# A change to a kernel

A Trainium2 kernel in raw Bass. Each change is traced through the code before it is run; then its result is given, and at the end why.

## The inputs

From the reference program:

~~~python
D_MODEL = 1024
BATCH = 1
SEQ = 2048
DEPTH = 1
DEC_BATCH = 1
DEC_SEQ = 32
PAST_LEN = 1024
CHUNK = 64
MIX_WIDTH = D_MODEL
D_POOL = MIX_WIDTH // 2
POOL_WINDOWS = (2, 4, 8, 16)
POOL_GROUPS = len(POOL_WINDOWS)
POOL_GC = D_POOL // POOL_GROUPS
POOL_HIST = max(POOL_WINDOWS) - 1
D_ATTN = MIX_WIDTH - D_POOL
HEAD_DIM = 64
N_HEADS = D_ATTN // HEAD_DIM
N_KV_HEADS = 2
KV_GROUP = N_HEADS // N_KV_HEADS
N_IDX_HEADS = 8
D_IDX = 32
TOPK_MAX = 256
Q_BLOCK = 128
NUM_BUCKETS = 32
MAX_DISTANCE = 1024
EPS = 1e-6
ATTN_SCALE = HEAD_DIM ** -0.5
INDEX_SCALE = (D_IDX ** -0.5) * (N_IDX_HEADS ** -0.5)
_IN_SIZES = (D_POOL, D_POOL, N_HEADS * HEAD_DIM, N_KV_HEADS * HEAD_DIM, N_KV_HEADS * HEAD_DIM,
             N_IDX_HEADS * D_IDX, D_IDX, N_IDX_HEADS, D_ATTN)
IN_COLS = sum(_IN_SIZES)
_SPLITS = tuple(int(s) for s in np.cumsum(_IN_SIZES)[:-1])
kernel_name = "hybrid_pool_dsa_streaming_step"
_drawn_inputs = setup_inputs
def setup_inputs(seed: int = 0) -> dict:
    key = jax.random.key(seed)
    ks = jax.random.split(key, 16)
    f32 = jnp.float32
    return {
        "x_prompt": jax.random.normal(ks[0], (BATCH, SEQ, D_MODEL), f32),
        "x_sample": jax.random.normal(ks[1], (DEC_BATCH, DEC_SEQ, D_MODEL), f32),
        "cache_k": jax.random.normal(ks[2], (DEPTH, DEC_BATCH, PAST_LEN, N_KV_HEADS, HEAD_DIM), f32),
        "cache_v": jax.random.normal(ks[3], (DEPTH, DEC_BATCH, PAST_LEN, N_KV_HEADS, HEAD_DIM), f32),
        "cache_kidx": jax.random.normal(ks[4], (DEPTH, DEC_BATCH, PAST_LEN, D_IDX), f32),
        "state_pool": jax.random.normal(ks[5], (DEPTH, DEC_BATCH, POOL_HIST, D_POOL), f32),
        "rel_bias": 0.5 * jax.random.normal(ks[6], (NUM_BUCKETS, N_HEADS), f32),
        "g_pre": 1.0 + 0.01 * jax.random.normal(ks[7], (DEPTH, D_MODEL), f32),
        "w_in": jax.random.normal(ks[8], (DEPTH, D_MODEL, IN_COLS), f32) * D_MODEL ** -0.5,
        "w_pool": jax.random.normal(ks[9], (DEPTH, POOL_GROUPS, POOL_GC, POOL_GC), f32) * POOL_GC ** -0.5,
        "pool_scale": 1.0 + 0.01 * jax.random.normal(ks[10], (DEPTH, D_POOL), f32),
        "w_out": jax.random.normal(ks[11], (DEPTH, MIX_WIDTH, D_MODEL), f32) * MIX_WIDTH ** -0.5,
        "g_post": 1.0 + 0.01 * jax.random.normal(ks[12], (DEPTH, D_MODEL), f32),
    }
def setup_inputs(seed=0):
    import zlib
    import numpy as np
    out = dict(_drawn_inputs(seed))
    spreads = {}
    factors = {}
    for name, (base, spread) in spreads.items():
        noise = np.random.default_rng([zlib.crc32(name.encode()), seed]).standard_normal(out[name].shape)
        drawn = base * np.exp(spread * noise) if base else spread * noise
        out[name] = __import__('jax').numpy.asarray(drawn.astype(out[name].dtype))
    for name, factor in factors.items():
        out[name] = (out[name] * factor).astype(out[name].dtype)
    return out
~~~

## The kernel

This version passes the check below. Parts that the changes do not touch are left out, as marked.

~~~python
from contextlib import ExitStack
import numpy as np
import concourse.bass as bass
from concourse import mybir
ALU = mybir.AluOpType
ACT = mybir.ActivationFunctionType
AX = mybir.AxisListType
F32 = mybir.dt.float32
F32R = mybir.dt.float32r
BF16 = mybir.dt.bfloat16
F16 = mybir.dt.float16
I32 = mybir.dt.int32
U32 = mybir.dt.uint32
U8 = mybir.dt.uint8
P = 128
D = 1024
DC = D // P
SEQ, DEC, PAST = 2048, 32, 1024
CHUNK = 64
NPT = SEQ // P
ST = NPT
NT = NPT + 1
TOKENS = NT * P
DPOOL, NG = 512, 4
HIST = 15
UOFF = 16
NH, HD, NKV, GRP = 8, 64, 2, 4
NIH, DI = 8, 32
TOPK = 256
NBUCKETS = 32
# ... lines 31 to 36 left out
FIRST_ORDER = [(kind, g) for g in range(4) for kind in ("GB", "Q", "GA", "U")]
LAST_ORDER = [(kind, g) for g in range(4) for kind in ("U", "GA")] + [(kind, g) for g in range(4) for kind in ("GB", "Q")]
GROUP = DC * P
# ... lines 40 to 47 left out
ALL_ROUNDS = 26
# ... lines 49 to 63 left out
def phase1_steps():
# ... lines 65 to 102 left out
    for b, (t0, nt) in enumerate(BLOCKS):
        last = b == len(BLOCKS) - 1
        ahead = [] if last else list(range(t0 + nt, t0 + nt + min(3, BLOCKS[b + 1][1])))
        todo = [(k, b, g) for k, g in (LAST_ORDER if last else FIRST_ORDER)]
# ... lines 107 to 179 left out
        elif k in ("Q", "U"):
            fa[s] = len(fa)
        elif k in ("GB", "GA"):
            fg[s] = len(fg)
        elif k in ("TR", "PL", "CK", "HIST", "NP"):
# ... lines 185 to 188 left out
def build(nc, A):
    ctx = ExitStack()
    with ctx:
        keep = {}
        def sb(stack, name, shape, dt):
            return stack.enter_context(nc.sbuf_tensor(name, shape, dt))
        def sem(name):
            return ctx.enter_context(nc.semaphore(name))
        def dram(name, shape, dt=F32):
            return nc.dram_tensor(name, shape, dt, kind="Internal").ap()
        q_dram = [dram(f"q_{part}_scratch", (P, NT, GRP, P)) for part in ("high", "low")]
        gb_dram = dram("gb_scratch", (P, GRP, TOKENS))
        ma_dram = dram("ma_scratch", (P, NG, TOKENS))
        s_dram = dram("s_scratch", (NT, P, SEQ))
        m_dram = dram("mask_scratch", (EARLY[-1] + 1, P, SEQ), BF16)
        g_dram = dram("bias_scratch", (NH, P, GLEN))
        k_dram = dram("sample_keys_scratch", (NKV, P, PAST + P))
        identf = sb(ctx, "identf", [P, P], F32)
# ... lines 207 to 212 stand in the diff
        xs = sb(ctx, "xs", [P, 3, D], F32)
        first_q = [nc.alloc_sbuf_tensor_at(f"first_q{i}", [P, NKV, GRP, P], F32R, offset=xs_at + 4 * D * i)
                   for i in range(3)]
        loaded |= {name: ctx.enter_context(nc.semaphore(name)) for name in ("qh_in0", "qh_in1", "ql_in0")}
# ... lines 217 to 225 stand in the diff
    dve.tensor_scalar(y.bitcast(I32), u.bitcast(I32), -0.5, MAGIC, ALU.mult, ALU.add).then_inc(done, 1)
    n += 1
    for three in (3.0, 12.0, 768.0):
        dve.wait_ge(done, n)
        dve.tensor_scalar(tmp, y, y, u, ALU.mult, ALU.mult).then_inc(done, 1)
        n += 1
        dve.wait_ge(done, n)
        dve.tensor_scalar(y, tmp, three, y, ALU.subtract, ALU.mult).then_inc(done, 1)
# ... lines 234 to 244 left out
def normalise(dve, done, n, B, scores, units):
    for s, unit in zip(scores, units):
        dve.tensor_scalar(s, s, unit, None, ALU.mult).then_inc(done, 1)
# ... lines 248 to 276 left out
def choose(dve, done, n, B, i, s):
    def link(ins):
        nonlocal n
        ins.then_inc(done, 1)
        n += 1
    half = half_width(ALL_ROUNDS - 1)
# ... lines 283 to 299 left out
def homes(home):
    EB = home[:, 0:6 * GROUP].rearrange("p (h n) -> p h n", h=NH)
    S0 = home[:, 6 * GROUP:8 * GROUP]
    wout = home[:, 8 * GROUP:16 * GROUP].rearrange("p (c n) -> p c n", c=DC)
    vx = home[:, 16 * GROUP:16 * GROUP + NPT * 3 * HD].rearrange("p (j a d) -> p j a d", j=NPT, a=3)
# ... lines 305 to 315 stand in the diff
    fa, fg, fd, fi = number(steps)
    norm_order = {s[1]: i for i, s in enumerate(x for x in steps if x[0] == "N")}
    pool_order = {s[1:]: i for i, s in enumerate(x for x in steps if x[0] == "PL")}
    with ExitStack() as st:
        WT = home[:, 16 * GROUP:16 * GROUP + DC * TMW].rearrange("p (c n) -> p c n", c=DC)
        WG = {part: home[:, i * GROUP:(i + 1) * GROUP].rearrange("p (c n) -> p c n", c=DC)
# ... lines 322 to 351 left out
        rows = sb(st, "rows", [HIST, 2, DPOOL], F32)
# ... lines 353 to 417 left out
        with nc.Block() as block:
            @block.sync
            def _(sp):
                def load_x(i, t):
# ... lines 422 to 424 left out
                    if t == ST:
                        sp.wait_ge(x_zeroed, 1)
                        sp.dma_start(xs[0:DEC, i % 3, :], A["x_sample"][0]).then_inc(x_in[i % 3], 16)
                    else:
                        sp.dma_start(xs[:, i % 3, :], A["x_prompt"][0, t * P:(t + 1) * P, :]).then_inc(x_in[i % 3], 16)
                order = sorted(norm_order, key=norm_order.get)
                load_x(0, order[0])
                sp.dma_start(gpre[:], A["g_pre"]).then_inc(gpre_in, 16)
                sp.dma_start(onehot, A["bucket_onehot"]).then_inc(bias_in, 16)
                sp.dma_start(relb[:], A["rel_bias"]).then_inc(bias_in, 16)
# ... lines 435 to 447 left out
                sp.dma_start(pscale[:], A["pool_scale"]).then_inc(small_in, 16)
                sp.dma_start(wpool[:], A["w_pool"][0].rearrange("g c d -> c g d")).then_inc(small_in, 16)
                sp.dma_start(fix[:], A["pool_fix"]).then_inc(small_in, 16)
# ... lines 451 to 456 left out
                sp.dma_start(rows[:, 0, :], A["state_pool"][0, 0]).then_inc(hist_in, 16)
                sp.dma_start(kc[:], A["cache_kidx"][0, 0].rearrange("(j p) d -> p j d", p=P)).then_inc(kc_in, 16)
# ... lines 459 to 470 left out
                def early_loads(s):
                    if s == ("GB", last_block, 0):
                        sp.wait_ge(fa_full, fa["H", ST, 1] + 1)
                        for i in range(2):
                            sp.wait_ge(qst_out[i], 16 * len(range(i, NG, 2)))
# ... lines 476 to 482 stand in the diff
                        sp.dma_start(EB, bass.AP(g_dram.tensor, P - 1, [[GLEN - 1, P], [P * GLEN, NH], [1, BIAS_W]]))\
                          .then_inc(loaded["eb_in"], 16)
                    elif s == ("GB", last_block, 1):
                        sp.wait_ge(fa_full, fa["TM", ST, 1] + 1)
                        for i in range(2):
                            sp.wait_ge(kq_out[i], 48 * len(range(i, NT, 2)))
                        for kv in range(NKV):
                            sp.dma_start(vx[:, :, 2 * kv, :],
                                         A["new_v_prompt"][0, 0, :, kv].rearrange("(j p) d -> p j d", p=P))\
                              .then_inc(loaded["v_in"], 16)
                    elif s == ("Q", last_block, 1):
# ... lines 494 to 498 left out
                        sp.dma_start(S0[:, 0:n], s_dram[EARLY[-1] + 1, :, 0:n]).then_inc(loaded["S_in0"], 16)
                for s in steps:
# ... lines 501 to 512 left out
                    elif s[0] == "TM":
# ... lines 514 to 522 left out
                        sp.dma_start(A[f"new_kidx_{new}"][0, 0, a:b], kq[0:r, i, 512:544]).then_inc(kq_out[i], 16)
# ... lines 524 to 650 left out
            def _(act):
# ... lines 652 to 666 left out
                for s in steps:
# ... lines 668 to 740 left out
                    elif s[0] == "TR":
                        _, t, part = s
# ... lines 743 to 753 left out
                        at = place_of(t) * P
# ... lines 755 to 783 left out
            def _(pe):
# ... lines 785 to 819 left out
                def aside(*s):
                    if s[0] == "TR":
                        _, t, part = s
                        o = tm_order[t]
                        bank = fd_bank(s)
# ... lines 825 to 835 left out
                    elif s[0] == "CK":
                        bank = fd_bank(s)
# ... lines 838 to 843 left out
                    elif s[0] == "PL":
                        b, g = s[1:]
                        T = width(b)
                        bank = fd_bank(s)
# ... lines 848 to 860 left out
                for s in steps:
                    if s[0] == "H":
# ... lines 863 to 865 left out
                        for half in range(2):
                            bank = fa_bank(("H", t, half))
# ... lines 868 to 872 left out
                    elif s[0] == "TM":
                        t = s[1]
                        tt = place_in_block(t)
                        for part, (a, b) in enumerate(((C_K, C_QI), (C_QI, C_GB))):
                            bank = fa_bank(("TM", t, part))
# ... lines 878 to 881 left out
                    elif s[0] in ("Q", "GA", "U", "GB"):
# ... lines 883 to 886 left out
                        if s[0] in ("GA", "GB"):
# ... lines 888 to 892 left out
                            bank, full = banks[2], fg_full
                        else:
                            bank, full = fa_bank(s), fa_full
                        contract(bank[:, 0:T], lambda c: WG[s[0], g][:, c, :], lambda c: hT[:, c, 0:T],
                                 inside[s]).then_inc(full, 1)
                    elif s[0] == "HIST":
                        bank = fd_bank(s)
# ... lines 900 to 904 left out
                    elif s[0] == "NP":
                        bank = fd_bank(s)
# ... lines 907 to 916 left out
            def _(dve):
# ... lines 918 to 923 left out
                for s in steps:
# ... lines 925 to 990 left out
                    elif s[0] == "HIST":
                        dve.wait_ge(fd_full, fd[s] + 1)
                        dve.wait_ge(u_ready, pool_order[len(BLOCKS) - 3, NG - 1] + 1)
                        at = UOFF + 2 * P
# ... lines 995 to 1009 left out
                    elif s[0] == "Q":
# ... lines 1011 to 1014 left out
                        dve.scalar_tensor_tensor(qlow[:, 0:T], banks[k % 2][:, 0:T], ATTN_SCALE,
                                                 qst[:, n_q % 2, 0:T], ALU.mult, ALU.subtract).then_inc(fa_free, 1)
# ... lines 1017 to 1031 left out
                    elif s[0] == "I":
# ... lines 1033 to 1041 left out
                        if h == 0:
                            dve.tensor_scalar(row, relu[:, k % 2, 0:b - a], w, None, ALU.mult).then_inc(relu_used, 1)
# ... lines 1044 to 1051 left out
                        dve.tensor_reduce(peak[:, c:c + 1], row, AX.X, ALU.max, apply_absolute_value=True).then_inc(dve_chain, 1)
# ... lines 1053 to 1061 left out
                        dve.tensor_scalar(unit[:, t:t + 1], peak[:, 0:1], 1e-20, None, ALU.max).then_inc(dve_chain, 1)
# ... lines 1063 to 1066 left out
                        bits = unit[:, t:t + 1].bitcast(I32)
                        dve.tensor_scalar(bits, bits, EXPONENT, None, ALU.bitwise_and).then_inc(dve_chain, 1)
                        n += 1
                        dve.wait_ge(dve_chain, n)
                        dve.tensor_scalar(bits, bits, -1.0, INVERSE, ALU.mult, ALU.add).then_inc(dve_chain, 1)
                        n += 1
# ... lines 1073 to 1079 stand in the diff
        return [(a, min(a + 512, n)) for a in range(0, n, 512)]
    def near(t, kt):
        return place_of(t) - kt < BIAS_TILES
    fx, fl, near_count = {}, {}, {}
    n_near = 0
    for t in range(NT):
# ... lines 1086 to 1091 stand in the diff
                n_near += near(t, kt)
                near_count[t, kv, kt] = n_near
    def queries(t):
        return P if t < NPT else DEC
    def jobs(t):
        return [(t, kv, kt) for kv in range(NKV) for kt in range(key_tiles(t))] if 0 <= t < NT else []
    def last_fl(t, kv=NKV - 1):
        return fl[t, kv, key_tiles(t) - 1]
    def last_fx(t):
        return fx[t, NH - 1, len(chunks(t)) - 1]
# ... lines 1102 to 1107 stand in the diff
    def searched(t):
        return FIRST <= t < NT
    def sslot(t):
        return (t - FIRST) % 3
    def in_order(*series):
        placed = []
        for s, (items, first, last) in enumerate(series):
            for i, x in enumerate(items):
                placed.append((first + (last - first) * i / max(len(items), 1), s, i, x))
        return [x for *_, x in sorted(placed, key=lambda e: e[:3])]
    def pe_step(t):
        before = t - 2 if 0 <= t - 2 < NT else None
# ... lines 1120 to 1134 stand in the diff
        pieces = []
        if searched(u):
            pieces = [("N", u)]
            for r in range(ZOOM_AT):
                pieces += [("K", u, r), ("T", u, r)]
        return in_order(([("E", *j) for j in jobs(t)], 0.0, 1.0), (pieces, 0.02, 0.96),
                        ([("Y", t - 2, 0)] if 0 <= t - 2 < NT else [], 0.5, 0.5),
# ... lines 1142 to 1151 stand in the diff
        act_junk = sb(st, "act_junk", [P, SEQ], U8)
        act_sum, act_side = (sb(st, f"act_search{i}", [P, 1], F32) for i in range(2))
        minus_cand = sb(st, "minus_cand", [P, 2], F32)
        enough = sb(st, "enough", [P, NT], F32)
        junk = sb(st, "max_junk", [P, 2, 512], BF16)
        qh = [first_q[0], first_q[1], sb(st, "qh2", [P, NKV, GRP, P], F32R)]
        ql = [first_q[2], sb(st, "ql1", [P, NKV, GRP, P], F32R)]
# ... lines 1159 to 1165 stand in the diff
        sq = sb(st, "sq", [P, 512], U8)
# ... lines 1167 to 1175 stand in the diff
        qh_in = [loaded["qh_in0"], loaded["qh_in1"], sem("qh_in2")]
        ql_in = [loaded["ql_in0"], sem("ql_in1")]
        gpost_in = sem("gpost_in")
        vx_set = sem("vx_set")
# ... lines 1180 to 1186 stand in the diff
        y_out = [sem(f"y_out{i}") for i in range(2)]
        dk = sem("dk")
        enough_set = sem("enough_set")
        halved, cand_taken = sem("halved"), sem("cand_taken")
# ... lines 1191 to 1197 stand in the diff
        sums_out, recip_done = sem("sums_out"), sem("recip_done")
        mean_done, yT_done = sem("mean_done"), sem("yT_done")
# ... lines 1200 to 1202 left out
        with nc.Block() as block:
            @block.sync
            def _(sp):
                def load_S(t):
                    if not searched(t):
                        return
                    if t >= FIRST + 3:
                        sp.wait_ge(S_used, t - FIRST - 2)
                    n = key_tiles(t) * P
                    sp.dma_start(S[sslot(t)][:, 0:n], s_dram[t, :, 0:n]).then_inc(S_in[sslot(t)], 16)
                def load_mask(t):
                    if t in EARLY:
                        if t >= 3:
                            sp.wait_ge(fl_full, last_fl(t - 3) + 1)
                        n = key_tiles(t) * P
                        sp.dma_start(mask[:, t % 3, 0:n], m_dram[t, :, 0:n]).then_inc(mask_in[t % 3], 16)
                def load_high(t):
                    if t < NT:
                        if t >= 3:
                            sp.wait_ge(fl_full, last_fl(t - 3) + 1)
                        load_q_tile(sp, qh[t % 3][:].bitcast(F32), q_dram[0], t, qh_in[t % 3])
                def load_low(t):
# ... lines 1225 to 1233 stand in the diff
                for t in range(NT + 3):
                    if t >= 1:
                        load_low(t + 1)
                        load_high(t + 2)
                    if t < NT:
                        if t >= 2:
# ... lines 1240 to 1245 stand in the diff
                    if 0 <= b < NT:
                        if b >= 2:
                            sp.wait_ge(o_full, 2 * (b - 1))
                        sp.dma_start(ma[:, b % 2], ma_dram[:, :, b * P:(b + 1) * P]).then_inc(ma_in[b % 2], 16)
                    if t == 1:
                        load_S(FIRST + 1)
                        load_S(FIRST + 2)
                        load_out_weights(1)
                        sp.dma_start(gpost[:], A["g_post"].broadcast_to([P, D])).then_inc(gpost_in, 16)
                    if t + 4 >= FIRST + 3:
                        load_S(t + 4)
                    if t >= 3:
                        b = t - 3
                        sp.wait_ge(res_done, b + 1)
                        if b < NPT:
                            sp.dma_start(A["y_prompt"][0, b * P:(b + 1) * P, :], osb[:, b % 2, :])\
                              .then_inc(y_out[b % 2], 16)
                        else:
                            sp.dma_start(A["y_sample"][0], osb[0:DEC, b % 2, :]).then_inc(y_out[b % 2], 16)
                    b = t - 2
                    if 0 <= b < NPT:
# ... lines 1267 to 1281 stand in the diff
            @block.gpsimd
            def _(pool):
                def mean(t):
# ... lines 1285 to 1293 left out
                    pool.tensor_tensor(yT[:, t % 2, :, 0:n], means.rearrange("p (j n) -> p j n", j=GRP),
                                       gb[:, t % 2].rearrange("p (j n) -> p j n", j=GRP)[:, :, 0:n], ALU.mult).then_inc(yT_done, 1)
# ... lines 1296 to 1301 left out
                for t in range(TOPK // P):
                    n = key_tiles(t) * P
# ... lines 1304 to 1317 stand in the diff
                            if t - 3 >= 0:
                                residual(t - 3)
                        if i < len(todo) and near(t, todo[i][2]):
                            _, kv, kt = todo[i]
                            k = fl[t, kv, kt]
# ... lines 1323 to 1329 left out
            def _(act):
                def take_sums(t, kv):
# ... lines 1332 to 1334 left out
                    own = slice(kv * HD, (kv + 1) * HD)
                    other = slice((1 - kv) * HD, (2 - kv) * HD)
                    n = GRP * queries(t)
                    act.activation(osum[own, t % 2, 0:n], wide[0][own, kv * 512:kv * 512 + n], ACT.Copy)\
# ... lines 1339 to 1345 stand in the diff
                waiting = []
                for t in range(NT + 2):
                    for kind, *at in act_step(t):
                        if kind == "N":
                            u = at[0]
                            s = S[sslot(u)][:, 0:key_tiles(u) * P]
                            act.wait_ge(S_in[sslot(u)], 16 * ((u - FIRST) // 3 + 1))
                            act.activation(s, s, ACT.Copy, scale=unit[:, u:u + 1]).then_inc(halved, 1)
# ... lines 1354 to 1364 left out
                        elif kind == "T":
                            u, r = at
                            if r == 0 and u >= FIRST + 2:
                                act.wait_ge(cand_taken, u - FIRST - 1)
# ... lines 1369 to 1378 left out
                        elif kind == "Y":
# ... lines 1380 to 1387 left out
                            act.activation(osb[:, b % 2, i * 512:(i + 1) * 512], wide[1][:, 0:512], ACT.Copy).then_inc(o_free, 1)
                        else:
                            _, kv, kt = at
                            k = fl[t, kv, kt]
                            act.wait_ge(fl_full, k + 1)
# ... lines 1393 to 1395 left out
                            act.activation(E[:, k % 4, :, 0:n],
                                           banks[2 + k % 2][:, 0:GRP * n].rearrange("p (j n) -> p j n", j=GRP), ACT.Exp).then_inc(fl_free, 1)
# ... lines 1398 to 1405 left out
            def _(pe):
                def max_logits(t, h, c):
# ... lines 1408 to 1414 stand in the diff
                    kv, j = divmod(h, GRP)
                    a, b = chunks(t)[c]
# ... lines 1417 to 1439 stand in the diff
                        pe.wait_ge(biased, near_count[t, kv, kt])
                    else:
                        pe.wait_ge(fl_free, k + 1)
                    if kt == 0 and t >= 1:
                        pe.wait_ge(sums_out, 4 * (t - 1) + 2 * (kv + 1))
# ... lines 1445 to 1450 stand in the diff
                              stop=(kt == key_tiles(t) - 1)).then_inc(pv_step, 1)
                def output(t, i, c):
# ... lines 1453 to 1466 left out
                for t in range(-1, NT + 2):
                    if t == NT:
                        for j in behind:
                            weighted_values(*j)
# ... lines 1471 to 1476 stand in the diff
                            logits(*at)
                            behind.append(at)
# ... lines 1479 to 1481 left out
            def _(dve):
                n = 0
                def link(ins):
                    nonlocal n
                    ins.then_inc(dk, 1)
                    n += 1
                def continue_search(u):
                    nonlocal n
                    dve.wait_ge(halved, HALVED * (u - FIRST + 1))
                    dve.tensor_scalar(B.cand[:], minus_cand[:, u % 2:u % 2 + 1], -1.0, None, ALU.mult)\
                       .then_inc(cand_taken, 1)
                    dve.wait_ge(cand_taken, u - FIRST + 1)
                def set_mask(u):
                    nonlocal n
                    w = key_tiles(u) * P
                    if u > FIRST:
                        dve.wait_ge(mask_done, u - FIRST)
                    n = choose(dve, dk, n, B, 0, S[sslot(u)][:, 0:w])
                    dve.wait_ge(fl_full, last_fl(u - 3) + 1)
                    dve.tensor_scalar(mask[:, u % 3, 0:w], B.reach[:, 0:w], MASKED, None, ALU.mult)\
                       .then_inc(mask_done, 1)
                    dve.memset(B.room[:], 0.0).then_inc(S_used, 1)
                def maximum(t, h, c):
                    if h == 0 and c == 0:
# ... lines 1506 to 1509 left out
                        else:
                            dve.wait_ge(mask_done, t - FIRST + 1)
                    k = fx[t, h, c]
                    a, b = chunks(t)[c]
                    dve.wait_ge(fx_full, k + 1)
                    if k >= 2:
# ... lines 1516 to 1530 stand in the diff
                    w = GRP * queries(t)
                    blocks = w // 32
                    sums = den[:, t % 2, 0:w]
                    link(dve.transpose(turned[:, 0:w], sums))
# ... lines 1535 to 1538 left out
                    dve.transpose(sums.rearrange("p (a b) -> p a b", b=32),
                                  inverse[:, 0:blocks].rearrange("p (a b) -> p a b", b=1).broadcast_to([P, blocks, 32]))                       .then_inc(recip_done, 1)
# ... lines 1541 to 1551 left out
                for t in range(-1, NT + 3):
                    for kind, *at in dve_step(t):
                        if kind == "R":
                            u, r = at
                            if r == ZOOM_AT:
                                continue_search(u)
                            n = halve(dve, dk, n, B, [S[sslot(u)][:, 0:key_tiles(u) * P]], r, r + 1)
# ... lines 1559 to 1565 stand in the diff
                            post_norm(*at)
                        else:
                            set_mask(*at)
INPUTS = ["x_prompt", "x_sample", "cache_k", "cache_v", "cache_kidx", "state_pool", "rel_bias", "g_pre", "w_in",
# ... lines 1570 to 1577 left out
def tables():
    rel = P - 1 - np.arange(GLEN)
    half = NBUCKETS // 2
# ... lines 1581 to 1609 left out
def program(nc, arrays):
    A = {n: nc.dram_tensor(n, a.shape, mybir.dt.from_np(a.dtype), kind="ExternalInput").ap() for n, a in arrays.items()}
    for n, shape in OUTPUTS.items():
        A[n] = nc.dram_tensor(n, shape, F32, kind="ExternalOutput").ap()
# ... lines 1614 to 1622 left out
~~~

## The check

Each version is built for the chip and then run in the instruction-level simulator with its race detector on. The run must end, and the outputs must be finite and agree with the reference within bounds. A version can fail by a data race, a semaphore race, a deadlock, NaN or inf, wrong values, a read of memory that it has not written, or a refusal by the build. The simulator fills memory that was never written with NaN and refuses most reads of bytes that still belong to an earlier tile.

## Change 1, to the kernel above

~~~diff
--- before.py
+++ after.py
@@ -207,6 +207,7 @@
         identb = sb(ctx, "identb", [P, P], BF16)
         onesb = sb(ctx, "onesb", [P, P], BF16)
         k2 = [sb(ctx, f"k2_{kv}", [P, SEQ], F32R) for kv in range(NKV)]
+        home_at = -(-nc.sbuf_base // 32) * 32
         home = sb(ctx, "home", [P, 16 * GROUP + DC * TMW], F32)
         loaded = {name: ctx.enter_context(nc.semaphore(name)) for name in ("eb_in", "v_in", "S_in0")}
         xs_at = nc.sbuf_base
@@ -217,9 +218,9 @@
         unit = sb(ctx, "unit", [P, NT], F32)
         banks = [ctx.enter_context(nc.psum_tensor(f"bank{i}", [P, 512], F32)) for i in range(4)]
         wide = [ctx.enter_context(nc.psum_tensor(f"wide{i}", [P, 1024], F32)) for i in range(2)]
-        phase1(nc, A, sb, sem, identf, identb, onesb, k2, home, loaded, unit, xs, first_q, banks, wide, q_dram, gb_dram,
+        phase1(nc, A, sb, sem, identf, identb, onesb, k2, home_at, home, loaded, unit, xs, first_q, banks, wide, q_dram, gb_dram,
                ma_dram, s_dram, m_dram, g_dram, k_dram)
-        phase2(nc, A, sb, sem, identf, identb, onesb, k2, home, loaded, unit, xs, first_q, banks, wide, q_dram, gb_dram,
+        phase2(nc, A, sb, sem, identf, identb, onesb, k2, home_at, home, loaded, unit, xs, first_q, banks, wide, q_dram, gb_dram,
                ma_dram, s_dram, m_dram, g_dram, k_dram)
 def inverse_root(dve, done, n, u, y, tmp):
     dve.wait_ge(done, n)
@@ -305,11 +306,11 @@
     ma = home[:, 16 * GROUP + NPT * 3 * HD:16 * GROUP + NPT * 3 * HD + 2 * NG * P]\
         .rearrange("p (i g n) -> p i g n", i=2, g=NG)
     return EB, S0, wout, vx, ma
-def load_q_tile(sp, out, part, t, came):
+def load_q_tile(sp, out, part, t, came, halves=2):
     both = part[:, t].rearrange("(k d) j n -> d k (j n)", k=NKV)
-    for half in range(2):
+    for half in range(halves):
         sp.dma_start(out[half * HD:(half + 1) * HD].rearrange("p k j n -> p k (j n)"), both).then_inc(came, 16)
-def phase1(nc, A, sb, sem, identf, identb, onesb, k2, home, loaded, unit, xs, first_q, banks, wide, q_dram, gb_dram, ma_dram,
+def phase1(nc, A, sb, sem, identf, identb, onesb, k2, home_at, home, loaded, unit, xs, first_q, banks, wide, q_dram, gb_dram, ma_dram,
            s_dram, m_dram, g_dram, k_dram):
     steps, inside = phase1_steps()
     in_projection = {piece for pieces in inside.values() for piece in pieces}
@@ -476,7 +477,7 @@
                         sp.wait_ge(qlow_out, 16 * NG)
                         load_q_tile(sp, first_q[0][:].bitcast(F32), q_dram[0], 0, loaded["qh_in0"])
                         load_q_tile(sp, first_q[1][:].bitcast(F32), q_dram[0], 1, loaded["qh_in1"])
-                        load_q_tile(sp, first_q[2][:].bitcast(F32), q_dram[1], 0, loaded["ql_in0"])
+                        load_q_tile(sp, first_q[2][:].bitcast(F32), q_dram[1], 0, loaded["ql_in0"], 1)
                         sp.wait_ge(fa_full, fa["U", last_block, 2] + 1)
                         sp.wait_ge(fg_full, fg["GA", last_block, 2] + 1)
                         sp.wait_ge(bias_out, 128)
@@ -1073,7 +1074,7 @@
                         blind, x = (slice(0, CHUNK), b - CHUNK) if t < NPT else (slice(0, P), PAST + DEC)
                         unseen = S[blind, i % 2, x - a:b - a]
                         dve.tensor_scalar(unseen, unseen, 0.0, small[blind, 3:4], ALU.mult, ALU.add).then_inc(s_ready, 1)
-def phase2(nc, A, sb, sem, identf, identb, onesb, k2, home, loaded, unit, xs, first_q, banks, wide, q_dram, gb_dram, ma_dram,
+def phase2(nc, A, sb, sem, identf, identb, onesb, k2, home_at, home, loaded, unit, xs, first_q, banks, wide, q_dram, gb_dram, ma_dram,
            s_dram, m_dram, g_dram, k_dram):
     def chunks(t):
         n = key_tiles(t) * P
@@ -1086,6 +1087,8 @@
         for h in range(NH):
             for c in range(len(chunks(t))):
                 fx[t, h, c] = len(fx)
+        if t < NPT:
+            fx["X", t] = len(fx)
         for kv in range(NKV):
             for kt in range(key_tiles(t)):
                 fl[t, kv, kt] = len(fl)
@@ -1102,6 +1105,8 @@
     max_banks = [banks[0][:], banks[1][:], wide[1][:, 512:1024]]
     def maxima_of(t):
         return [(t, h, c) for h in range(NH) for c in range(len(chunks(t)))] if 0 <= t < NT else []
+    def maxima_from(t):
+        return 0.08 if t < ST else 0.3
     NSK = PAST // P + 1
     FIRST = EARLY[-1] + 1
     HALVED = 1 + 3 * ZOOM_AT
@@ -1120,15 +1125,17 @@
         outs = [("O", before, i, c) for i in range(2) for c in range(DC)]
         outs = outs if before is not None else []
         return in_order(([("A", *j) for j in jobs(t)], 0.0, 1.0),
-                        ([("M", *m) for m in maxima_of(t + 1)], 0.08, 0.78),
+                        ([("M", *m) for m in maxima_of(t + 1)], maxima_from(t + 1), 0.78),
+                        ([("X", t + 1)] if t + 1 < NPT else [], 0.86, 0.86),
                         (outs[:8], 0.04, 0.46), (outs[8:], 0.54, 0.98))
     def dve_step(t):
         u = t + 2
         rounds = [("R", u, r) for r in range(ZOOM_AT, ALL_ROUNDS)] if searched(u) else []
-        return in_order((rounds, 0.0, 0.8), ([("M", *m) for m in maxima_of(t + 1)], 0.08, 0.78),
+        return in_order((rounds, 0.0, 0.86), ([("M", *m) for m in maxima_of(t + 1)], maxima_from(t + 1), 0.78),
                         ([("I", t - 1)] if 0 <= t - 1 < NT else [], 0.2, 0.2),
                         ([("P", t - 3)] if 0 <= t - 3 < NT else [], 0.5, 0.5),
                         ([("S", t + 1)] if 0 <= t + 1 < NT else [], 0.79, 0.79),
+                        ([("X", t + 1)] if t + 1 < NPT else [], 0.87, 0.87),
                         ([("C", u)] if searched(u) else [], 0.9, 0.9))
     def act_step(t):
         u = t + 3
@@ -1142,10 +1149,13 @@
                         ([("Y", t - 2, 1)] if 0 <= t - 2 < NT else [], 1.0, 1.0))
     with ExitStack() as st:
         EB, S0, wout, vx, ma = homes(home)
-        vxs = sb(st, "vxs", [P, NSK, 3, HD], F32)
-        k2s = [sb(st, f"k2s{kv}", [P, NSK * P], F32R) for kv in range(NKV)]
+        k2u = [sb(st, f"k2u_{kv}", [P, SEQ], F32R) for kv in range(NKV)]
         gpost = sb(st, "gpost", [P, D], F32)
+        S1_at = -(-nc.sbuf_base // 32) * 32
         S1 = sb(st, "S2", [P, 2, SEQ], F32)
+        vxs = nc.alloc_sbuf_tensor_at("vxs", [P, NSK, 3, HD], F32, offset=S1_at + 4 * SEQ)
+        k2s = [nc.alloc_sbuf_tensor_at(f"k2s{kv}", [P, NSK * P], F32R, offset=at)
+               for kv, at in enumerate((home_at + 4 * 6 * GROUP, S1_at))]
         S = [S0, S1[:, 0, :], S1[:, 1, :]]
         B = Search(sb, st, 1, SEQ)
         mask = sb(st, "mask", [P, 3, SEQ], BF16)
@@ -1159,7 +1169,7 @@
         gb = sb(st, "gb", [P, 2, 512], F32)
         xr = sb(st, "xr", [P, D], F32)
         E = sb(st, "E", [P, 4, GRP, P], F32)
-        shift = sb(st, "shift", [P, 2, NH, P], BF16)
+        shift = sb(st, "shift", [P, NH, DEC], BF16)
         osum = sb(st, "osum", [P, 2, 512], F32)
         den = sb(st, "den", [P, 2, 512], F32)
         yT = sb(st, "yT", [P, 2, 4, P], F32)
@@ -1167,9 +1177,11 @@
         turned = sb(st, "turned", [P, 512], F32)
         inverse = sb(st, "inverse", [P, 16], F32)
         mxp = sb(st, "mxp", [P, NH, 4], F32)
-        nmax = sb(st, "nmax", [P, NH], F32)
+        nmax_wide = sb(st, "nmax_wide", [P, P], F32)
+        nmax = nmax_wide[:, HD:HD + NH]
         ss2 = sb(st, "ss2", [P, NT, 2], F32)
         root = sb(st, "root", [P, 4], F32)
+        maxima_used = sb(st, "maxima_used", [P, 1], F32)
         osb = sb(st, "osb", [P, 2, D], F32)
         eb_in, v_in = loaded["eb_in"], loaded["v_in"]
         wout_in = sem("wout_in")
@@ -1180,7 +1192,7 @@
         S_in = [loaded["S_in0"], sem("S_in1"), sem("S_in2")]
         S_used = sem("S_used")
         mask_in = [sem(f"mask_in{i}") for i in range(3)]
-        ks_in = sem("ks_in")
+        ks_in, vxs_in = sem("ks_in"), sem("vxs_in")
         gb_in = [sem(f"gb_in{i}") for i in range(2)]
         ma_in = [sem(f"ma_in{i}") for i in range(2)]
         xr_in = sem("xr_in")
@@ -1191,7 +1203,8 @@
         mask_done = sem("mask_done")
         plain_mask = sem("plain_mask")
         fx_full, fx_free = sem("fx_full"), sem("fx_free")
-        shift_done = sem("shift_done")
+        nmax_set, shift_done = sem("nmax_set"), sem("shift_done")
+        k2u_in, k2u_ones = [sem(f"k2u_in{i}") for i in range(2)], sem("k2u_ones")
         fl_full, fl_free = sem("fl_full"), sem("fl_free")
         biased = sem("biased")
         pv_step = sem("pv_step")
@@ -1225,9 +1238,14 @@
                     if t < NT:
                         if t >= 2:
                             sp.wait_ge(fl_full, last_fl(t - 2) + 1)
-                        load_q_tile(sp, ql[t % 2][:].bitcast(F32), q_dram[1], t, ql_in[t % 2])
+                        load_q_tile(sp, ql[t % 2][:].bitcast(F32), q_dram[1], t, ql_in[t % 2], 1 if t < NPT else 2)
+                def copy_high_keys(i, a, b):
+                    for kv in range(NKV):
+                        sp.dma_start(k2u[kv][0:HD, a:b].bitcast(F32), k2[kv][0:HD, a:b].bitcast(F32)).then_inc(k2u_in[i], 16)
+                copy_high_keys(0, 0, 4 * P)
                 load_mask(2)
                 load_high(2)
+                copy_high_keys(1, 4 * P, SEQ)
                 def load_out_weights(i):
                     sp.dma_start(home[:, (8 + 4 * i) * GROUP:(12 + 4 * i) * GROUP],
                                  A["w_out"][:, 4 * i * GROUP:4 * (i + 1) * GROUP]).then_inc(wout_in, 16)
@@ -1240,6 +1258,17 @@
                             sp.wait_ge(yT_done, t - 1)
                         sp.dma_start(gb[:, t % 2].rearrange("p (j n) -> p j n", j=GRP),
                                      gb_dram[:, :, t * P:(t + 1) * P]).then_inc(gb_in[t % 2], 16)
+                    if t == ST - 1:
+                        sp.wait_ge(vx_set, 2)
+                        sp.wait_ge(S_used, NT - FIRST)
+                        for kv in range(NKV):
+                            sp.dma_start(k2s[kv][:].bitcast(F32), k_dram[kv]).then_inc(ks_in, 16)
+                        for kv in range(NKV):
+                            sp.dma_start(vxs[:, 0:PAST // P, 2 * kv, :],
+                                         A["cache_v"][0, 0, :, kv].rearrange("(j p) d -> p j d", p=P))\
+                              .then_inc(vxs_in, 16)
+                            sp.dma_start(vxs[0:DEC, PAST // P, 2 * kv, :], A["new_v_sample"][0, 0, :, kv])\
+                              .then_inc(vxs_in, 16)
                     if t == 0:
                         load_out_weights(0)
                     b = t - 1
@@ -1267,15 +1296,6 @@
                         sp.dma_start(xr[:], A["x_prompt"][0, b * P:(b + 1) * P, :]).then_inc(xr_in, 16)
                     elif b == ST:
                         sp.dma_start(xr[0:DEC], A["x_sample"][0]).then_inc(xr_in, 16)
-                    if t == 4:
-                        sp.wait_ge(vx_set, 2)
-                        for kv in range(NKV):
-                            sp.dma_start(k2s[kv][:].bitcast(F32), k_dram[kv]).then_inc(ks_in, 16)
-                            sp.dma_start(vxs[:, 0:PAST // P, 2 * kv, :],
-                                         A["cache_v"][0, 0, :, kv].rearrange("(j p) d -> p j d", p=P))\
-                              .then_inc(ks_in, 16)
-                            sp.dma_start(vxs[0:DEC, PAST // P, 2 * kv, :], A["new_v_sample"][0, 0, :, kv])\
-                              .then_inc(ks_in, 16)
                     load_mask(t + 3)
                 for i in range(2):
                     sp.wait_ge(y_out[i], 16 * len(range(i, NT, 2)))
@@ -1304,14 +1324,22 @@
                     pool.memset(mask[:, t, 0:n], 0.0).then_inc(plain_mask, 1)
                     pool.wait_ge(plain_mask, 2 * t + 1)
                     pool.memset(mask[0:CHUNK, t, n - CHUNK:n], MASKED).then_inc(plain_mask, 1)
+                pool.memset(nmax_wide[:], 0.0).then_inc(k2u_ones, 1)
+                for kv in range(NKV):
+                    pool.wait_ge(k2u_ones, 1 + kv)
+                    pool.tensor_copy(k2u[kv][HD:P, :].rearrange("p (a n) -> p a n", n=P),
+                                     onesb[HD:P, :].rearrange("p (a n) -> p a n", a=1).broadcast_to([P - HD, NPT, P]))                        .then_inc(k2u_ones, 1)
+                pool.wait_ge(k2u_ones, 1 + NKV)
                 pool.memset(vx[:, :, 1, :], 2.0).then_inc(vx_set, 1)
                 for t in range(FIRST, NT):
                     pool.memset(enough[:, t:t + 1], key_tiles(t) * P - 2.0 * TOPK + 1.5).then_inc(enough_set, 1)
-                pool.memset(vxs[:], 2.0).then_inc(vx_set, 1)
                 pool.wait_ge(eb_in, 16)
                 for t in range(NT + 3):
                     todo = jobs(t)
                     for i in range(len(todo) + 1):
+                        if t == ST - 2 and i == len(todo) // 2:
+                            pool.wait_ge(S_used, ST - 2 - FIRST + 1)
+                            pool.memset(vxs[:], 2.0).then_inc(vx_set, 1)
                         if i == len(todo) // 3 and 0 <= t - 1 < NT:
                             mean(t - 1)
                         if i == 2 * len(todo) // 3:
@@ -1339,7 +1367,7 @@
                        .then_inc(sums_out, 1)
                     act.activation(den[own, t % 2, 0:n], wide[0][other, kv * 512:kv * 512 + n], ACT.Copy)\
                        .then_inc(sums_out, 1)
-                load_q_tile(act, ql[1][:].bitcast(F32), q_dram[1], 1, ql_in[1])
+                load_q_tile(act, ql[1][:].bitcast(F32), q_dram[1], 1, ql_in[1], 1)
                 def halved_by(t, r, part):
                     return HALVED * (t - FIRST) + 1 + 3 * r + part
                 act.wait_ge(enough_set, NT - FIRST)
@@ -1408,7 +1436,7 @@
                     if h == 0 and c == 0:
                         pe.wait_ge(qh_in[t % 3], 32 * (t // 3 + 1))
                         if t == ST:
-                            pe.wait_ge(ks_in, 96)
+                            pe.wait_ge(ks_in, 32)
                     k = fx[t, h, c]
                     if k >= 3:
                         pe.wait_ge(fx_free, k - 2)
@@ -1417,23 +1445,37 @@
                     keys = k2[kv] if t < NPT else k2s[kv]
                     pe.matmul(max_banks[k % 3][:, 0:b - a], qh[t % 3][:, kv, j, :], keys[:, a:b], start=True, stop=True)\
                       .then_inc(fx_full, 1)
+                def turn_maxima(t):
+                    k = fx["X", t]
+                    pe.wait_ge(nmax_set, t + 1)
+                    pe.wait_ge(fx_free, k - 2)
+                    pe.transpose(max_banks[k % 3][:, 0:P], nmax_wide[:], identf[:]).then_inc(fx_full, 1)
                 def logits(t, kv, kt):
                     k = fl[t, kv, kt]
                     if kv == 0 and kt == 0:
-                        pe.wait_ge(ql_in[t % 2], 32 * (t // 2 + 1))
+                        pe.wait_ge(ql_in[t % 2], 16 * (t // 2 + 1) + 16 * (t == ST))
                         pe.wait_ge(shift_done, t + 1)
+                        if t == 0:
+                            pe.wait_ge(k2u_ones, 1 + NKV)
+                            pe.wait_ge(k2u_in[0], 16 * NKV)
+                        if t == 4:
+                            pe.wait_ge(k2u_in[1], 16 * NKV)
                     if k >= 2:
                         pe.wait_ge(fl_free, k - 1)
                     n = queries(t)
                     bank = banks[2 + k % 2][:, 0:GRP * n].rearrange("p (j n) -> p j n", j=GRP)
                     keys = (k2[kv] if t < NPT else k2s[kv])[:, kt * P:(kt + 1) * P]
+                    high = (k2u[kv] if t < NPT else k2s[kv])[:, kt * P:(kt + 1) * P]
                     pe.matmul(bank, keys, qh[t % 3][:, kv, :, 0:n], start=True, stop=False)
-                    pe.matmul(bank, keys, ql[t % 2][:, kv, :, 0:n], start=False, stop=False)
-                    pe.matmul(bank, mask[:, t % 3, kt * P:(kt + 1) * P],
-                              identb[:, 0:n].rearrange("p (a n) -> p a n", a=1).broadcast_to([P, GRP, n]),
-                              start=False, stop=False)
-                    pe.matmul(bank, onesb[:], shift[:, t % 2, kv * GRP:(kv + 1) * GRP, 0:n], start=False, stop=True)\
-                      .then_inc(fl_full, 1)
+                    pe.matmul(bank, high, ql[t % 2][:, kv, :, 0:n], start=False, stop=False)
+                    hide = pe.matmul(bank, mask[:, t % 3, kt * P:(kt + 1) * P],
+                                     identb[:, 0:n].rearrange("p (a n) -> p a n", a=1).broadcast_to([P, GRP, n]),
+                                     start=False, stop=t < NPT)
+                    if t < NPT:
+                        hide.then_inc(fl_full, 1)
+                    else:
+                        pe.matmul(bank, onesb[:], shift[:, kv * GRP:(kv + 1) * GRP, 0:n], start=False, stop=True)\
+                          .then_inc(fl_full, 1)
                 def weighted_values(t, kv, kt):
                     k = fl[t, kv, kt]
                     if near(t, kt):
@@ -1445,6 +1487,8 @@
                     if k == 0:
                         pe.wait_ge(v_in, 32)
                         pe.wait_ge(vx_set, 1)
+                    if t == ST and kv == 0 and kt == 0:
+                        pe.wait_ge(vxs_in, 64)
                     values, n = (vx if t < NPT else vxs), queries(t)
                     pe.matmul(wide[0][:, kv * 512:kv * 512 + GRP * n].rearrange("p (j n) -> p j n", j=GRP),
                               values[:, kt, kv:kv + 2, :].rearrange("p a d -> p (a d)"), E[:, k % 4, :, 0:n], start=(kt == 0),
@@ -1471,6 +1515,8 @@
                     for kind, *at in pe_step(t):
                         if kind == "M":
                             max_logits(*at)
+                        elif kind == "X":
+                            turn_maxima(*at)
                         elif kind == "O":
                             output(*at)
                         else:
@@ -1516,15 +1562,31 @@
                         dve.wait_ge(fx_free, k - 1)
                     dve.tensor_tensor_reduce(junk[:, k % 2, 0:b - a], max_banks[k % 3][:, 0:b - a], mask[:, t % 3, a:b],
                                              1.0, LEAST, ALU.add, ALU.max, mxp[:, h, c:c + 1]).then_inc(fx_free, 1)
-                def set_shift(t):
+                def set_maxima(t):
+                    if t == 0:
+                        dve.wait_ge(k2u_ones, 1)
                     dve.wait_ge(fx_free, last_fx(t) + 1)
-                    link(dve.tensor_reduce(nmax[:], mxp[:, :, 0:len(chunks(t))], AX.X, ALU.max, negate=True))
+                    if t < NPT:
+                        dve.tensor_reduce(nmax, mxp[:, :, 0:len(chunks(t))], AX.X, ALU.max, negate=True)\
+                           .then_inc(nmax_set, 1)
+                        return
+                    link(dve.tensor_reduce(nmax, mxp[:, :, 0:len(chunks(t))], AX.X, ALU.max, negate=True))
                     dve.wait_ge(dk, n)
+                    dve.tensor_tensor(shift[:], identb[:, 0:DEC].rearrange("p (a n) -> p a n", a=1).broadcast_to([P, NH, DEC]),
+                                      nmax.rearrange("p (h a) -> p h a", a=1).broadcast_to([P, NH, DEC]), ALU.mult)\
+                       .then_inc(shift_done, 1)
+                def set_shift_rows(t):
+                    k = fx["X", t]
+                    dve.wait_ge(fx_full, k + 1)
                     if t >= 2:
                         dve.wait_ge(fl_full, last_fl(t - 2) + 1)
-                    dve.tensor_tensor(shift[:, t % 2], identb[:].rearrange("p (a n) -> p a n", a=1).broadcast_to([P, NH, P]),
-                                      nmax[:].rearrange("p (h a) -> p h a", a=1).broadcast_to([P, NH, P]), ALU.mult)\
+                    own = slice(HD, P)
+                    rows = max_banks[k % 3][own, 0:P].rearrange("p (a n) -> p a n", a=1).broadcast_to([HD, NH, P])
+                    head = identf[own, HD:HD + NH].rearrange("p (h a) -> p h a", a=1).broadcast_to([HD, NH, P])
+                    dve.tensor_tensor(ql[t % 2][own].rearrange("p k j n -> p (k j) n"), rows, head, ALU.mult)\
                        .then_inc(shift_done, 1)
+                    dve.wait_ge(shift_done, t + 1)
+                    dve.memset(maxima_used[:], 0.0).then_inc(fx_free, 1)
                 def invert_sums(t):
                     nonlocal n
                     dve.wait_ge(sums_out, 4 * (t + 1))
@@ -1559,7 +1621,9 @@
                         elif kind == "M":
                             maximum(*at)
                         elif kind == "S":
-                            set_shift(*at)
+                            set_maxima(*at)
+                        elif kind == "X":
+                            set_shift_rows(*at)
                         elif kind == "I":
                             invert_sums(*at)
                         elif kind == "P":
~~~

### Trace

1. Hunks in order.
 - `home_at` is taken just before `home` and passed to both phases.
 - `load_q_tile` gains `halves`; the early load of `first_q[2]` (tile 0's low query) now fills partitions 0–63 only.
 - `fx` gains an entry `("X", t)` for t < 16; `maxima_from` starts tile 16's maxima at 0.3.
 - `pe_step` and `dve_step` gain X at 0.86 and 0.87; the R rounds run to 0.86.
 - `k2u` (2 × [128, 2048] F32R) is new. `vxs` and `k2s` become aliases inside S1 and S0.
 - `shift` shrinks to [P, 8, 32]. `nmax` becomes columns 64–71 of `nmax_wide`. `maxima_used` is new.
 - Semaphores: `vxs_in`, `nmax_set`, `k2u_in[2]`, `k2u_ones` added; `ks_in` split.
 - SP copies high keys, and the sample loads move from t == 4 to t == 15. Pool zeroes `nmax_wide`, writes ones to `k2u`, and sets `vxs` at t == 14.
 - PE gains `turn_maxima`; `logits` drops the shift matmul for t < 16. DVE's `set_shift` splits into `set_maxima` and `set_shift_rows`.

2. Space per partition. Added: `k2u` 16384, `nmax_wide` 512 against 32, `maxima_used` 4. Removed: `vxs` 6912, `k2s` 9216, `shift` 4096 to 512. The net is about 2.8 KB less, so this closes.

3. Arithmetic of the new shift. `nmax_wide` holds −max of head h in column 64+h, zeros elsewhere. Its transpose puts head h's row at partition 64+h. `head` is `identf[64:128, 64:72]`, so `ql` row 64+h for head h is −max and all other upper rows are 0. The stationary `k2u` has ones in partitions 64–127, so the second matmul adds exactly −max to every key. F32R rounding of −max is common to all keys of a query and cancels in the softmax. The lost low-query × low-key product is second order. Whether partitions 0–63 of `k2[kv]` are the high part stands in left-out lines; `copy_high_keys` treats both kv alike.

4. Operand legality. X's multiply reads one PSUM operand and one SBUF operand, both starting at partition 64, and writes `ql` at 64. The Trainium skill's VectorE limit is one tensor input from PSUM, and this has one. The transpose is fp32 into an fp32 bank of 128 columns. The Pool copy touches SBUF only. All legal.

5. Numbering of `fx`. With one chunk, tile 0's M entries are 0–7 and X is 8; tile 1 starts at 9. `turn_maxima(0)` waits `fx_free` 6, which covers entry 5, the last user of bank 8 % 3 = 2. PE for k = 9 needs 7, for k = 11 needs 9. Is the bank freed too soon? `set_shift_rows` waits `shift_done` t+1 before `memset(maxima_used)` increments `fx_free`, so the PSUM read has landed. `set_maxima` waits `last_fx(t) + 1`, or 8 for tile 0, where only M entries can have brought it there. `junk` at k waits k−1, still covering entry k−2. Closed.

6. Does dropping the `dk` link leave `mxp` or `nmax` open? `set_maxima` increments `nmax_set`; PE waits `nmax_set` t+1 before the transpose; DVE waits `fx_full` k+1 before X, hence before tile t+1's first write of `mxp` and the next `nmax`. That chain closes both, including the ST write of `nmax` after X(15). `nmax_wide` zeros come first because DVE waits `k2u_ones` 1 at t == 0.

7. `ql` writers. For t < 16 DMA fills partitions 0–63, DVE 64–127, all 8 × 128 columns. DVE waits `last_fl(t - 2) + 1` before overwriting the slot PE read for t−2. Tile 0's slot, over `xs`, is written by DVE in phase 2 before `shift_done` 1. Counts on `ql_in[0]`: 16 at t = 0, 128 at t = 14, then two DMAs for t = 16 give 160; the wait is 16·9 + 16 = 160. `ql_in[1]`: 16 at t = 1, 128 at t = 15. Tile 16's upper half overwrites DVE's tile 14 data only after `last_fl(14) + 1`. Closed.

8. `k2u`. Pool's increments run 1, 2, 3, each behind a wait; PE waits 3. The DMAs bring 32 to each `k2u_in`, and PE waits 32. The first copy covers 512 columns, tiles 0–3; the second is waited at t == 4. DMA and Pool touch disjoint partitions. Closed.

9. Aliases. `k2s` needs 9·128·4 = 4608 bytes inside 8192-byte S0 and S1[:, 0]; `vxs` needs 9·192·4 = 6912 inside S1[:, 1]. `home_at + 4·6·GROUP` is S0's start. SP's loads at t == 15 wait `S_used` NT − FIRST, so every search is finished, and `vx_set` 2 puts them after the memset.

10. Is the memset of `vxs` at t == 14 early? It waits `S_used` 15 − FIRST, meaning tile 14's mask is done. Slot 2 must have no later user: (14 − FIRST) % 3 must be 2, so FIRST must be a multiple of 3. With FIRST = 3 or 6, tile 15 uses slot 0 and tile 16 slot 1, and the memset is safe. With FIRST = 4 or 5, tile 15 or 16 would still use slot 2. `EARLY` is in left-out lines, so the printed lines do not settle this; the wait's odd constant fits a multiple of 3. `load_S(17)` returns at once, so nothing reloads the slot.

11. New counts. `ks_in` receives 2 × 16 = 32, waited before tile 16's first maximum; later logits follow on PE. `vxs_in` receives 4 × 16 = 64, waited before tile 16's first values. `vx_set` 1 is the `vx` memset, as Pool increments that one first.

12. Deadlock by steps. At PE X(t+1), 0.86, PE needs DVE's S at 0.79. DVE before that needs I(t−1), P(t−3), and R fed by ACT's previous step; none needs PE past 0.86. DVE's X at 0.87 needs PE's logits up to 0.86, which need Pool's `mean(t-1)` and `residual(t-3)`, fed by I at 0.2 and P at 0.5, already passed.
 SP at t == 15 waits for C(16), at the end of DVE step 14, which needs `last_fl(13)` and X(15) from PE step 14. SP's earlier waits, `last_fl(14)` and `yT_done` 14, belong to step 14 also. PE step 15 then meets M(16) at 0.3 with the loads issued. Pool's wait at t == 14 is for C(14), DVE step 12. No cycle appears.

13. Tile 16. `set_maxima(16)` links through `dk`, writes the 32-column `shift`, and increments `shift_done` to 17, which logits(16) awaits. `onesb` times `shift` gives nmax per query as before; `hide` has `stop=False` there, and each path has exactly one `fl_full` increment. Closed.

14. No fault follows from the printed lines. The riskiest new access is the `vxs` memset over S[2], closed by `pool.wait_ge(S_used, ST - 2 - FIRST + 1)` provided FIRST is a multiple of 3. The second doubt is the layout of `k2`. The forecast is a pass.

Verdict before the run: it passes the check (chance of passing: 82 in 100).

### Result

The version passed the check. It also gave the right result on a Trainium2 chip.

## Why change 1 passed

A near version read memory that it had not written, or went out of bounds:

~~~text
RuntimeError: Attempt to read data for sbuf tensor k2u_0 (id: 60) accessed memory that's potentially conflicting with
  - k2u_bits_6995 (line 1154, 
~~~

From that version to this one:

~~~diff
--- before.py
+++ after.py
@@ -1150,7 +1150,5 @@
     with ExitStack() as st:
         EB, S0, wout, vx, ma = homes(home)
-        k2u_at = -(-nc.sbuf_base // 32) * 32
         k2u = [sb(st, f"k2u_{kv}", [P, SEQ], F32R) for kv in range(NKV)]
-        k2u_bits = nc.alloc_sbuf_tensor_at("k2u_bits", [P, NKV * SEQ], F32, offset=k2u_at)
         gpost = sb(st, "gpost", [P, D], F32)
         S1_at = -(-nc.sbuf_base // 32) * 32
@@ -1328,7 +1326,9 @@
                     pool.memset(mask[0:CHUNK, t, n - CHUNK:n], MASKED).then_inc(plain_mask, 1)
                 pool.memset(nmax_wide[:], 0.0).then_inc(k2u_ones, 1)
-                pool.wait_ge(k2u_ones, 1)
-                pool.memset(k2u_bits[HD:P, :], 1.0).then_inc(k2u_ones, 1)
-                pool.wait_ge(k2u_ones, 2)
+                for kv in range(NKV):
+                    pool.wait_ge(k2u_ones, 1 + kv)
+                    pool.tensor_copy(k2u[kv][HD:P, :].rearrange("p (a n) -> p a n", n=P),
+                                     onesb[HD:P, :].rearrange("p (a n) -> p a n", a=1).broadcast_to([P - HD, NPT, P]))                        .then_inc(k2u_ones, 1)
+                pool.wait_ge(k2u_ones, 1 + NKV)
                 pool.memset(vx[:, :, 1, :], 2.0).then_inc(vx_set, 1)
                 for t in range(FIRST, NT):
@@ -1457,5 +1457,5 @@
                         pe.wait_ge(shift_done, t + 1)
                         if t == 0:
-                            pe.wait_ge(k2u_ones, 2)
+                            pe.wait_ge(k2u_ones, 1 + NKV)
                             pe.wait_ge(k2u_in[0], 16 * NKV)
                         if t == 4:
~~~

The place where it most easily breaks is the upper half of `k2u`: the second logits matmul reads all 128 partitions of `k2u[kv]`, so rows 64–127 must hold ones written under that tensor's own name. The passing version writes them by `pool.tensor_copy(k2u[kv][HD:P, :]...` from `onesb`, each copy incrementing `k2u_ones`; PE waits `k2u_ones` 1 + NKV = 3 and `k2u_in[0]` 32 before tile 0's logits, and `k2u_in[1]` 32 at t == 4.

The near version wrote the ones with `pool.memset(k2u_bits[HD:P, :], 1.0)`, where `k2u_bits` was an F32 tensor laid by `alloc_sbuf_tensor_at` over both `k2u` tensors. Its message names `k2u_0` as the tensor read and `k2u_bits` as the conflicting one: the simulator refuses most reads through one name of bytes last written through another, this one included. The rule comes from the message and the stated check. The message is cut off and names no reading instruction; the matmul with `high` is the likely one. The wait for 2 there covered the memset of `nmax_wide` and that of `k2u_bits`, so order was not what differed.

The sample aliases obey the same rule, each under its own name: `vxs` is memset after tile 14's search, `k2s` and `vxs` are loaded after all the searches, and PE reads them behind `ks_in` 32 and `vxs_in` 64. The near version on a chip: not run.

The trace in hindsight. Step 8 decided it, with the counts 3 and 32; it closed order and partitions but did not spell out that the ones are written under the name `k2u`, the point on which the near version fell.

`FIRST`'s value is in left-out lines, so the doubt of step 10 was open as said; the pass settles it for the simulator and the chip gave the right result.

Step 3 rested on left-out lines for `k2`'s layout, and step 10 on the value of `FIRST`, which it left open.

To carry over. When a change lays one SBUF tensor over another or fills part of a new one, check that every byte read was last written under the name it is read by, and that a wait covers each writer.
